# A change to a kernel

A Trainium2 kernel in Tile. Each change is traced through the code before it is run; then its result is given, and at the end why.

## The inputs

From the reference program:

~~~python
D_MODEL = 1024
BATCH = 1
SEQ = 512
DEPTH = 2
HEAD_DIM = 64
N_BRANCH = 4
BRANCH_WIDTH = D_MODEL // N_BRANCH
POOL_WINDOWS = (2, 4, 8, 16)
N_POOL_GROUPS = len(POOL_WINDOWS)
POOL_GROUP = BRANCH_WIDTH // N_POOL_GROUPS
CONV_K = 3
MOBA_HEADS = BRANCH_WIDTH // HEAD_DIM
MOBA_BLOCK = 256
MOBA_TOPK = 3
MOBA_Q_CHUNK = 64
FOX_HEADS = BRANCH_WIDTH // HEAD_DIM
FOX_Q_BLOCK = 128
D_FF = 4 * D_MODEL
ROPE_THETA = 500000.0
ROPE_DIM = HEAD_DIM // 4
ALPHA = (2 * DEPTH) ** 0.25
BETA = (8 * DEPTH) ** -0.25
LN_EPS = 1e-5
FORGET_BIAS_INIT = 2.0
IN_SPLIT_WIDTHS = (BRANCH_WIDTH,) * 10 + (FOX_HEADS, N_BRANCH * D_MODEL)
IN_WIDTH = 10 * BRANCH_WIDTH + FOX_HEADS + N_BRANCH * D_MODEL
FORGET_COL0 = 10 * BRANCH_WIDTH
kernel_name = "hybrid_parallel_pool_conv_moba_fox_block"
_drawn_inputs = setup_inputs
def setup_inputs(seed: int = 0) -> dict:
    key = jax.random.key(seed)
    ks = jax.random.split(key, 24)
    f32 = jnp.float32
    nrm = lambda k, shape, s: jax.random.normal(k, shape, f32) * s
    x = jax.random.normal(ks[0], (BATCH, SEQ, D_MODEL), f32)
    c = jax.random.normal(ks[1], (BATCH, D_MODEL), f32)
    offsets = jax.random.randint(ks[2], (BATCH, 1), 0, 1024, dtype=jnp.int32)
    positions = jnp.arange(SEQ, dtype=jnp.int32)[None, :] + offsets
    w_ada = nrm(ks[3], (DEPTH, D_MODEL, 6 * D_MODEL), D_MODEL ** -0.5)
    b_ada = nrm(ks[4], (DEPTH, 6 * D_MODEL), 0.01)
    w_in = nrm(ks[5], (DEPTH, D_MODEL, IN_WIDTH), D_MODEL ** -0.5)
    b_in_raw = nrm(ks[6], (DEPTH, IN_WIDTH), 0.01)
    forget_b = FORGET_BIAS_INIT + nrm(ks[7], (DEPTH, FOX_HEADS), 0.1)
    b_in = jnp.concatenate([b_in_raw[:, :FORGET_COL0], forget_b,
                            b_in_raw[:, FORGET_COL0 + FOX_HEADS:]], axis=-1)
    w_pool = nrm(ks[8], (DEPTH, N_POOL_GROUPS, POOL_GROUP, POOL_GROUP), POOL_GROUP ** -0.5)
    pool_scale = 1.0 + nrm(ks[9], (DEPTH, BRANCH_WIDTH), 0.02)
    conv_w = nrm(ks[10], (DEPTH, CONV_K, BRANCH_WIDTH), CONV_K ** -0.5)
    w_branch = nrm(ks[11], (DEPTH, N_BRANCH, BRANCH_WIDTH, D_MODEL), BRANCH_WIDTH ** -0.5)
    w_o = nrm(ks[12], (DEPTH, D_MODEL, D_MODEL), BETA * D_MODEL ** -0.5)
    ln1_g = 1.0 + nrm(ks[13], (DEPTH, D_MODEL), 0.02)
    ln1_b = nrm(ks[14], (DEPTH, D_MODEL), 0.02)
    w_up = nrm(ks[15], (DEPTH, D_MODEL, D_FF), D_MODEL ** -0.5)
    b_up = nrm(ks[16], (DEPTH, D_FF), 0.01)
    w_down = nrm(ks[17], (DEPTH, D_FF, D_MODEL), BETA * D_FF ** -0.5)
    ln2_g = 1.0 + nrm(ks[18], (DEPTH, D_MODEL), 0.02)
    ln2_b = nrm(ks[19], (DEPTH, D_MODEL), 0.02)
    return {"x": x, "c": c, "positions": positions, "w_ada": w_ada, "b_ada": b_ada,
            "w_in": w_in, "b_in": b_in, "w_pool": w_pool, "pool_scale": pool_scale,
            "conv_w": conv_w, "w_branch": w_branch, "w_o": w_o, "ln1_g": ln1_g, "ln1_b": ln1_b,
            "w_up": w_up, "b_up": b_up, "w_down": w_down, "ln2_g": ln2_g, "ln2_b": ln2_b}
def setup_inputs(seed=0):
    import zlib
    import numpy as np
    out = dict(_drawn_inputs(seed))
    spreads = {}
    factors = {'b_ada': 3.251, 'pool_scale': 22.263, 'b_up': 8.0}
    for name, (base, spread) in spreads.items():
        noise = np.random.default_rng([zlib.crc32(name.encode()), seed]).standard_normal(out[name].shape)
        drawn = base * np.exp(spread * noise) if base else spread * noise
        out[name] = __import__('jax').numpy.asarray(drawn.astype(out[name].dtype))
    for name, factor in factors.items():
        out[name] = (out[name] * factor).astype(out[name].dtype)
    return out
~~~

## The kernel

This version passes the check below. Parts that the changes do not touch are left out, as marked.

~~~python
from contextlib import ExitStack
import concourse.bass as bass
import concourse.tile as tile
from concourse import mybir
from concourse._compat import with_exitstack
F32 = mybir.dt.float32
F32R = mybir.dt.float32r
BF16 = mybir.dt.bfloat16
I32 = mybir.dt.int32
AF = mybir.ActivationFunctionType
ALU = mybir.AluOpType
AX = mybir.AxisListType
PSUM = bass.MemoryType.PSUM
P = 128
D = 1024
T = 512
NT = T // P
KD = D // P
DEPTH = 2
FF = 4096
ALPHA = (2 * DEPTH) ** 0.25
EPS = 1e-5
C_MASK, C_TRI, C_ROT, C_IDENT, C_ICNT, C_IW, C_INV = 0, 128, 256, 384, 512, 544, 546
NCONST = 547
UNITS = 23
RAW_BUFS = 2
WHL_BUFS = 4
WHB_BUFS = 3
AW_BUFS = 2
T2_BUFS = 5
NH = 4
MOD_ACT = 2
O_OUTER = 4
D_OUTER = 28
GROUPS = [(0, 1), (1, 1), (2, 2), (4, 2), (6, 2)]
@with_exitstack
def decoder_kernel(ctx, tc, x, c, positions, w_ada, b_ada, w_in, b_in, w_pool, pool_scale, conv_w,
                   w_branch, w_o, ln1_g, ln1_b, w_up, b_up, w_down, ln2_g, ln2_b, consts, out):
    nc = tc.nc
    V, S, G, TE = nc.vector, nc.scalar, nc.gpsimd, nc.tensor
    cp = ctx.enter_context(tc.tile_pool(name="cp", bufs=1))
    up = ctx.enter_context(tc.tile_pool(name="up", bufs=UNITS))
    wp = ctx.enter_context(tc.tile_pool(name="wp", bufs=1))
    tp = ctx.enter_context(tc.tile_pool(name="tp", bufs=T2_BUFS))
    sp = ctx.enter_context(tc.tile_pool(name="sp", bufs=6))
    pp = ctx.enter_context(tc.tile_pool(name="pp", bufs=1, space=PSUM))
    cnt = [0]
    def nm(s):
        cnt[0] += 1
        return f"{s}_{cnt[0]}"
    def unit(shape=(P, 1024), dt=F32):
        return up.tile(list(shape), dt, tag="unit", name=nm("unit"))
    def t2(n=512, dt=F32):
        return tp.tile([P, n], dt, tag="t2", name=nm("t2"))
    def small(n=1, tag="s1"):
        return sp.tile([P, n], F32, tag=tag, name=nm("s"))
    PB = {"mm": 3, "br": 1, "S": 2, "tr": 2}
    def bank(tag):
        return pp.tile([P, 512], F32, tag=tag, name=nm("ps_" + tag), bufs=PB[tag])
    def rd(ap):
        return ap.bitcast(F32)
    def split(hi, lo, src):
        S.copy(hi, src)
        V.tensor_tensor(lo, src, rd(hi), op=ALU.subtract)
    def mm3(ps, wh, wl, ah, al, first, last):
        TE.matmul(ps, wh, ah, start=first, stop=False)
        TE.matmul(ps, wh, al, start=False, stop=False)
        TE.matmul(ps, wl, ah, start=False, stop=last)
    def load(dst, src):
        ins = nc.sync.dma_start(dst, src)
        if ordered[0]:
            tc.keep_in_program_order(ins)
            ordered[1] = ins.ins.name
        else:
            tc.add_manual_dep(ins.ins, ordered[1], mybir.DependencyInfo(
                mybir.DependencyClass.NoSync, mybir.DependencyReason.DATA), reason="after the start")
        return ins
    ordered = [True, None]
    later = []
    def flush_stores():
        while later:
            G.dma_start(*later.pop(0))
    c8 = cp.tile([KD, P], F32, name="c8")
    cst = cp.tile([P, NCONST], F32, name="cst")
    S.dma_start(c8, c[0].rearrange("(r p) -> r p", p=P))
    S.dma_start(cst, consts)
    xs = [unit() for _ in range(NT)]
    for i in range(NT):
        load(xs[i], x[0, i * P:(i + 1) * P, :])
    posi = t2(dt=I32)
    G.dma_start(posi, positions.broadcast_to([P, T]))
    ident = cst[:, C_IDENT:C_IDENT + P]
    mhalf = cp.tile([P, 1], F32, name="mhalf")
    G.memset(mhalf, -0.5)
    uT = wp.tile([P, KD, 2, T], F32R, name="uT")
    HALF = [slice(0, 512), slice(512, 1024)]
    scol, ccol = cp.tile([P, KD], F32, name="scol"), cp.tile([P, KD], F32, name="ccol")
    ps = bank("tr")
    TE.transpose(ps[:, :KD], c8, ident[:KD, :KD])
    V.tensor_copy(ccol, ps[:, :KD])
    S.activation(scol, ccol, AF.Tanh, scale=0.5)
    V.tensor_scalar(scol, scol, 1.0, 0.5, op0=ALU.add, op1=ALU.mult)
    V.tensor_tensor(scol, scol, ccol, op=ALU.mult)
    def mean_rstd(xt, sums):
        nmean, rstd = small(), small()
        if len(sums) == 2:
            V.tensor_scalar(nmean, sums[0], sums[1], -1.0 / D, op0=ALU.add, op1=ALU.mult)
        else:
            V.tensor_scalar(nmean, sums[0], -1.0 / D, None, op0=ALU.mult)
        S.activation(t2(1024, BF16), xt, AF.Square, bias=nmean, accum_out=rstd)
        return nmean, rstd
    def finish_rstd(rstd):
        V.tensor_scalar(rstd, rstd, 1.0 / D, EPS, op0=ALU.mult, op1=ALU.add)
        G.tensor_tensor(rstd, rstd, mhalf, op=ALU.pow)
    for xt in xs:
        st, mv, nb = small(12, "bn"), small(2, "mv"), small()
        for h in range(2):
            V.bn_stats(st[:, 6 * h:6 * h + 6], xt[:, HALF[h]])
        V.bn_aggr(mv, st.rearrange("p (a b) -> p a b", a=2))
        rstd = small()
        V.tensor_scalar(rstd, mv[:, 1:2], EPS, None, op0=ALU.add)
        G.tensor_tensor(rstd, rstd, mhalf, op=ALU.pow)
        V.tensor_scalar(nb, mv[:, 0:1], rstd, -1.0, op0=ALU.mult, op1=ALU.mult)
        S.activation(xt, xt, AF.Identity, bias=nb, scale=rstd)
    identb = cp.tile([P, P], BF16, name="identb")
    maskb = cp.tile([P, P], BF16, name="maskb")
    tri = cp.tile([P, P], F32R, name="tri")
    rot = cp.tile([P, P], F32R, name="rot")
    ones = cp.tile([P, P], F32R, name="ones")
    V.tensor_scalar(ones, ident, 0.0, 1.0, op0=ALU.mult, op1=ALU.add)
    V.tensor_copy(identb, ident)
    V.tensor_copy(maskb, cst[:, C_MASK:C_MASK + P])
    V.tensor_copy(tri, cst[:, C_TRI:C_TRI + P])
    V.tensor_copy(rot, cst[:, C_ROT:C_ROT + P])
    B_IN, B_GATE, B_UP, B_CONV, B_PS, B_ADA = 0, 18, 50, 82, 88, 90
    ADA_ROW = {0: B_ADA, 1: B_ADA + 8, 3: B_ADA + 16, 4: B_ADA + 24}
    cols, hgate, qbias, stage = [], [], [], []
    def bias_rows(l):
        st = unit()[:, 0:P]
        stage.append(st)
        def rows(dst, src, n):
            load(st[dst:dst + n, :], src.rearrange("(r p) -> r p", p=P))
        rows(B_ADA, b_ada[l, 0:2 * D], 16)
        rows(B_ADA + 16, b_ada[l, 3 * D:5 * D], 16)
        rows(B_IN, b_in[l, 0:2304], 18)
        rows(B_GATE, b_in[l, 2564:6660], 32)
        rows(B_UP, b_up[l], 32)
        load(st[B_CONV:B_CONV + 6, :], conv_w[l].rearrange("k (t p) -> (k t) p", p=P))
        rows(B_PS, pool_scale[l], 2)
    def bias_columns(l):
        st = stage[l]
        ps = bank("tr")
        n = B_ADA + 32
        TE.transpose(ps[:, :n], st[:n], ident[:n, :n])
        cl = cp.tile([P, n], F32, name=f"cols{l}")
        V.tensor_copy(cl, ps[:, :n])
        for ch in (1, 4):
            a = cl[:, ADA_ROW[ch]:ADA_ROW[ch] + KD]
            V.tensor_scalar(a, a, 1.0, None, op0=ALU.add)
        cols.append(cl)
        hg = cp.tile([P, 32], F32, name=f"hgate{l}")
        V.tensor_scalar(hg, cl[:, B_GATE:B_GATE + 32], 0.5, None, op0=ALU.mult)
        hgate.append(hg)
        qb = cp.tile([P, 18], F32, name=f"qb{l}")
        V.tensor_scalar(qb, cl[:, 0:18], 0.125, None, op0=ALU.mult)
        qbias.append(qb)
    dp = ctx.enter_context(tc.tile_pool(name="dp", bufs=1, space=bass.MemoryType.DRAM))
    xmid = dp.tile([2, T, D], F32, name="xmid")
    csd = dp.tile([P, 2, T], F32, name="csd")
    def rotary_tables(cossin):
        COS, SIN = cossin[:, 0], cossin[:, 1]
        ang, kk = t2(), t2()
        V.tensor_copy(ang, posi)
        V.tensor_scalar(ang, ang, cst[:, C_INV:C_INV + 1], None, op0=ALU.mult)
        MAGIC = 12582912.0
        V.tensor_scalar(kk, ang, 0.15915494309189535, MAGIC, op0=ALU.mult, op1=ALU.add)
        V.tensor_scalar(kk, kk, MAGIC, None, op0=ALU.subtract)
        for part in (6.28125, 0.0019350051879882812, 3.0199159819812327e-07):
            V.scalar_tensor_tensor(ang, kk, -part, ang, op0=ALU.mult, op1=ALU.add)
        V.tensor_scalar(ang, ang, 3.1415925, -3.1415925, op0=ALU.min, op1=ALU.max)
        S.activation(SIN, ang, AF.Sin)
        S.activation(kk, ang, AF.Sin, scale=0.5)
        V.tensor_tensor(kk, kk, kk, op=ALU.mult)
        V.tensor_scalar(COS, kk, -2.0, 1.0, op0=ALU.mult, op1=ALU.add)
        G.dma_start(csd, cossin)
    adac = [[None] * 6 for _ in range(DEPTH)]
    gate_row = [[None] * 6 for _ in range(DEPTH)]
    def ada_cols(l, ch, t0, hl, n, ps, c0, act=False):
        for t in range(n):
            for a in range(2):
# ... lines 191 to 198 left out
    def ada_chunk(l, ch):
        acc = unit()
        gate = ch in (2, 5)
        if gate:
            G.memset(acc, 0.0)
            load(acc[0:1, :], b_ada[l:l + 1, ch * D:(ch + 1) * D])
        for h in range(2):
            for k in range(KD):
                aw = wp.tile([P, 512], F32, tag="aw", name=nm("aw"), bufs=AW_BUFS)
                c0 = ch * D + h * 512
                load(aw, w_ada[l, k * P:(k + 1) * P, c0:c0 + 512])
                a = acc[:, h * 512:h * 512 + 512]
                if k == 0 and not gate:
                    V.tensor_scalar(a, aw, scol[:, 0:1], None, op0=ALU.mult)
                else:
                    V.scalar_tensor_tensor(a, aw, scol[:, k:k + 1], a, op0=ALU.mult, op1=ALU.add)
                yield
        hl = [unit((P, 2, 512), F32R) for _ in range(2)]
        for h in range(2):
            split(hl[h][:, 0], hl[h][:, 1], acc[:, h * 512:h * 512 + 512])
        if gate:
            row = unit()
            for h in range(2):
                ps = bank("br")
                TE.matmul(ps, ones, hl[h][:, 0], start=True, stop=False)
                TE.matmul(ps, ones, hl[h][:, 1], start=False, stop=True)
                S.copy(row[:, h * 512:h * 512 + 512], ps)
            gate_row[l][ch] = row
        else:
            ps = bank("br")
            adac[l][ch] = cp.tile([P, KD], F32, name=f"ada{l}_{ch}")
            for h in range(2):
                ada_cols(l, ch, 4 * h, hl[h], 4, ps, 8 * h)
    pending = []
    def ada_step(n=1):
        for _ in range(n):
            while pending:
                try:
                    next(pending[0])
                    break
                except StopIteration:
                    pending.pop(0)
    def ada_flush():
        while pending:
            ada_step()
    def norm_tail(xt, grow, gb, bb, ps):
        sums = [small(), small()]
        for h in range(2):
            cs = HALF[h]
            V.tensor_tensor(ps[h], ps[h], grow[:, cs], op=ALU.mult)
            V.scalar_tensor_tensor(xt[:, cs], xt[:, cs], ALPHA, ps[h], op0=ALU.mult, op1=ALU.add,
                                   accum_out=sums[h])
        nmean, rstd = mean_rstd(xt, sums)
        t = unit()
        V.scalar_tensor_tensor(t, xt, nmean, gb, op0=ALU.add, op1=ALU.mult)
# ... lines 254 to 259 left out
        return sums
    def modulate(l, sc, sh, xt, sums, i):
        nmean, rstd = mean_rstd(xt, sums)
        finish_rstd(rstd)
        V.tensor_tensor(nmean, nmean, rstd, op=ALU.mult)
# ... lines 265 to 284 left out
    def load_raw(shape, parts, tag="raw"):
        raw = wp.tile([P] + list(shape), F32, tag=tag, name=nm(tag), bufs=RAW_BUFS)
        for dst, src in parts:
# ... lines 288 to 290 left out
    def whl(shape):
        return wp.tile([P] + list(shape), F32R, tag="whl", name=nm("whl"), bufs=WHL_BUFS)
    def kcols(w, c0, n):
        return w[:, c0:c0 + n].rearrange("(k p) m -> p k m", p=P)
    def col_weights(w, c0, n=256):
        raw = load_raw((KD, n), [(lambda r: r, kcols(w, c0, n))])
        for j in range(n // P):
            t = whl((2, KD, P))
            split(t[:, 0], t[:, 1], raw[:, :, j * P:(j + 1) * P])
            yield t
    def project(w, tiles, evac, nh):
        heads = []
        for ci, c0 in enumerate(tiles):
            for j, t in enumerate(col_weights(w, c0)):
                idx = 2 * ci + j
                if idx < nh:
                    ps = bank("mm" if idx < PB["mm"] else "br")
                    for k in range(KD):
                        mm3(ps[:, 0:256], t[:, 0, k], t[:, 1, k], uT[:, k, 0, 0:256], uT[:, k, 1, 0:256],
                            k == 0, k == KD - 1)
                    heads.append((idx, ps, t))
                    if len(heads) == nh:
                        for i2, p2, tt in heads:
                            for k in range(KD):
                                mm3(p2[:, 256:512], tt[:, 0, k], tt[:, 1, k], uT[:, k, 0, 256:512],
                                    uT[:, k, 1, 256:512], k == 0, k == KD - 1)
                            evac(i2, p2)
                else:
                    ps = bank("mm")
                    for k in range(KD):
                        mm3(ps, t[:, 0, k], t[:, 1, k], uT[:, k, 0], uT[:, k, 1], k == 0, k == KD - 1)
                    evac(idx, ps)
                if idx >= nh + 1:
                    flush_stores()
                ada_step(ada_rate[0])
    ada_rate = [2]
    def evac_split(dst, ps, bias):
        S.activation(dst[:, 0], ps, AF.Identity, bias=bias)
        V.scalar_tensor_tensor(dst[:, 1], ps, bias, rd(dst[:, 0]), op0=ALU.add, op1=ALU.subtract)
    def token_values(l, c0, n):
        w = w_in[l]
        vb = sp.tile([P, 260], F32, tag="vb", name=nm("vb"), bufs=2)
        load(vb[:, :n], b_in[l:l + 1, c0:c0 + n].broadcast_to([P, n]))
        raw = load_raw((KD, n), [(lambda r: r, kcols(w, c0, n))])
        th, tl = whl((KD, n)), whl((KD, n))
        split(th, tl, raw)
        vh, vl = unit((P, NT, 256), F32R), unit((P, NT, 256), F32R)
        z = None
        if n > 256:
            z = small(16, "z")
        for i in range(NT):
            ps = bank("mm")
            cs = slice(i * P, (i + 1) * P)
            for k in range(KD):
                mm3(ps[:, :n], uT[:, k, 0, cs], uT[:, k, 1, cs], th[:, k], tl[:, k], k == 0, k == KD - 1)
            vt = t2()
            V.tensor_tensor(vt[:, :n], ps[:, :n], vb[:, :n], op=ALU.add)
            split(vh[:, i], vl[:, i], vt[:, 0:256])
            if z is not None:
                V.tensor_copy(z[:, 4 * i:4 * i + 4], vt[:, 256:260])
        return vh, vl, z
    def attention(qs, ks, vh, vl, bias):
        ys = []
        for pr in range(2):
            y = unit((P, 2, T), F32R)
            ys.append(y)
            for hh in range(2):
                h = 2 * pr + hh
                hp = slice(64 * hh, 64 * hh + 64)
                vs = slice(P * pr, P * pr + P)
                pta = unit((P, 2, 2, 256), F32R)
                ptb = [unit((P, 4, 256), F32R) for _ in range(2)]
                pts = [[pta[:, a], ptb[a]] for a in range(2)]
                for a in range(2):
                    G.memset(rd(pts[a][0][:, 1, 0:P]), 0.0)
                    G.memset(rd(pts[a][1][:, 3, 0:P]), 0.0)
                for i in range(NT):
                    nv = P * (i + 1)
                    n = max(256, nv)
                    qc = slice(i * P, (i + 1) * P)
                    sps = bank("S")
                    TE.matmul(sps[:, :n], qs[pr][hp, 0, qc], ks[pr][hp, 0, :n], start=True, stop=False)
                    TE.matmul(sps[:, qc], identb, maskb, start=False, stop=False)
                    if bias is not None:
                        hb = slice(32 * h, 32 * h + 32)
                        TE.matmul(sps[:, :n], bias[0][hb, qc], bias[1][hb, :n], start=False, stop=False,
                                  tile_position=(32 * h, 0))
                    TE.matmul(sps[:, :n], qs[pr][hp, 0, qc], ks[pr][hp, 1, :n], start=False, stop=False)
                    TE.matmul(sps[:, :n], qs[pr][hp, 1, qc], ks[pr][hp, 0, :n], start=False, stop=True)
                    mx, sm = small(), small()
                    V.reduce_max(mx, sps[:, :nv], axis=AX.X, negate=True)
                    pr_ = t2()
                    S.activation(pr_[:, :nv], sps[:, :nv], AF.Exp, bias=mx, accum_out=sm)
                    V.reciprocal(sm, sm)
                    V.tensor_scalar(pr_[:, :nv], pr_[:, :nv], sm, None, op0=ALU.mult)
                    tps = bank("tr")
                    for j in range(i + 1):
                        TE.transpose(tps[:, j * P:(j + 1) * P], pr_[:, j * P:(j + 1) * P], ident)
                    oc = slice((i % 2) * P, (i % 2) * P + P)
                    src = tps[:, :nv].rearrange("p (j q) -> p j q", q=P)
                    split(pts[0][i // 2][:, 0:i + 1, oc], pts[1][i // 2][:, 0:i + 1, oc], src)
                av = bank("mm")
                for half in range(2):
                    nj = 2 * half + 2
                    oc = slice(256 * half, 256 * half + 256)
                    for j in range(nj):
                        mm3(av[:, oc], vh[:, j, vs], vl[:, j, vs], pts[0][half][:, j], pts[1][half][:, j],
                            j == 0, j == nj - 1)
                split(y[hp, 0], y[hp, 1], av[hp, :])
        return ys
    def forget_rows(z):
        mn, e, s, s2, acc = (small(16, "lf") for _ in range(5))
        V.tensor_scalar(mn, z, 0.0, None, op0=ALU.min)
        S.activation(e, z, AF.Abs)
        S.activation(e, e, AF.Exp, scale=-1.0)
        V.tensor_scalar(s, e, 2.0, None, op0=ALU.add)
        V.reciprocal(s, s)
        V.tensor_tensor(s, s, e, op=ALU.mult)
        V.tensor_tensor(s2, s, s, op=ALU.mult)
        V.tensor_scalar(acc, s2, 1.0 / 15, None, op0=ALU.mult)
        for q in (13, 11, 9, 7, 5, 3):
            V.scalar_tensor_tensor(acc, acc, 1.0 / q, s2, op0=ALU.add, op1=ALU.mult)
        V.scalar_tensor_tensor(acc, acc, 1.0, s, op0=ALU.add, op1=ALU.mult)
        V.scalar_tensor_tensor(acc, acc, -2.0, mn, op0=ALU.mult, op1=ALU.add)
        lh = sp.tile([P, 16], F32R, tag="lh", name=nm("lh"), bufs=2)
        ll = sp.tile([P, 16], F32R, tag="lh", name=nm("ll"), bufs=2)
        V.tensor_copy(lh, acc)
        V.tensor_tensor(ll, acc, rd(lh), op=ALU.subtract)
        ps = bank("br")
        for i in range(NT):
            for j in range(i + 1):
                for a, lx in enumerate((lh, ll)):
                    TE.matmul(ps[:, 4 * i:4 * i + 4], tri if j == i else ones, lx[:, 4 * j:4 * j + 4],
                              start=(j == 0 and a == 0), stop=(j == i and a == 1))
        cum = small(16, "lf")
        V.tensor_copy(cum, ps[:, 0:16])
        ch = sp.tile([P, 16], F32R, tag="lh", name=nm("ch"), bufs=2)
        V.tensor_copy(ch, cum)
        c4 = cum.rearrange("p (i h) -> p i h", h=4)
        h4 = rd(ch).rearrange("p (i h) -> p i h", h=4)
        stg = unit((P, 2, NT, 4, 32))
        stq, stk = stg[:, 0], stg[:, 1]
        G.memset(stg, 0.0)
        G.memset(stq[:, :, :, 2:4], 1.0)
        G.memset(stk[:, :, :, 0:2], 1.0)
        V.tensor_copy(stq[:, :, :, 0], h4)
        V.tensor_tensor(stq[:, :, :, 1], c4, h4, op=ALU.subtract)
        V.tensor_scalar(stk[:, :, :, 2], stq[:, :, :, 0], -1.0, None, op0=ALU.mult)
        V.tensor_scalar(stk[:, :, :, 3], stq[:, :, :, 1], -1.0, None, op0=ALU.mult)
        res = unit((P, 2, T), F32R)
        for a in range(2):
            ps = bank("tr")
            for i in range(NT):
                TE.transpose(ps[:, i * P:(i + 1) * P], stg[:, a, i].rearrange("p h c -> p (h c)"), ident)
            S.copy(res[:, a], ps)
        return res[:, 0], res[:, 1]
    def bcast(row):
        b = unit()
        load(b, row.broadcast_to([P, 1024]))
        return b
    def out_project(w, nk, n_outer, act, finish, g_row, b_row, xsrc):
        accs = []
        for tags in (("tr", "tr"), ("S", "S"), ("mm", "mm"), ("mm", "br")):
            accs.append([bank(t) for t in tags])
        def block(k, i, ah, al, wh, wl):
            cs = slice(i * P, (i + 1) * P)
# ... lines 457 to 459 left out
        held = []
        raw = None
# ... lines 462 to 487 left out
    def first_projection(w, tiles, evac):
        n = 2 * len(tiles)
        banks = [bank(t) for t in ("mm", "mm", "mm", "br", "S", "S")[:n]]
        adac[0][0], adac[0][1] = cp.tile([P, KD], F32, name="ada0_0"), cp.tile([P, KD], F32, name="ada0_1")
        wts = [None] * KD
        def load_ada(k0, g):
            kp = 4 // g
            aw = [unit((P, kp, 2, g * P)) for _ in range(2 * g)]
            for a, t in enumerate(aw):
                for q in range(2):
                    load(t[:, :, q], kcols(w_ada[0, kp * P * a:kp * P * (a + 1)], q * D + k0 * P, g * P))
            return aw
        def load_rows(k):
            raw = unit((P, n // 2, 256))
            a = 0
            while a < n // 2:
                b = a + 1
                while b < n // 2 and tiles[b] == tiles[b - 1] + 256:
                    b += 1
                load(raw[:, a:b].rearrange("p a m -> p (a m)"),
                     w[k * P:(k + 1) * P, tiles[a]:tiles[b - 1] + 256])
                a = b
            return raw
        def ada_first(k0, g, aw):
            kp = 4 // g
            both = unit((P, 2, 2 * g * P))
            for kk in range(KD):
                src = aw[kk // kp][:, kk % kp].rearrange("p q m -> p (q m)")
                acc = both[:, kk % 2]
                if kk < 2:
                    V.tensor_scalar(acc, src, scol[:, kk:kk + 1], None, op0=ALU.mult)
                else:
                    V.scalar_tensor_tensor(acc, src, scol[:, kk:kk + 1], acc, op0=ALU.mult, op1=ALU.add)
            V.tensor_tensor(both[:, 0], both[:, 0], both[:, 1], op=ALU.add)
            return both[:, 0]
        def ada_sums(k0, g, acc):
            hl = unit((P, 2, 2 * g * P), F32R)
            split(hl[:, 0], hl[:, 1], acc)
            ps = bank("tr")
            for q in range(2):
                ada_cols(0, q, k0, hl[:, :, q * g * P:(q + 1) * g * P], g, ps, 2 * g * q, True)
        def prepare(k, raw):
            ps = bank("tr")
            for i in range(NT):
                TE.transpose(ps[:, i * P:(i + 1) * P], xs[i][:, k * P:(k + 1) * P], ident)
            v = t2()
            S.activation(v, ps, AF.Identity, bias=adac[0][0][:, k:k + 1], scale=adac[0][1][:, k:k + 1])
            split(uT[:, k, 0], uT[:, k, 1], v)
            wts[k] = whl((2, n // 2, 256))
            split(wts[k][:, 0], wts[k][:, 1], raw)
        def products(k):
            for m in range(n):
                ms = slice((m % 2) * P, (m % 2) * P + P)
                mm3(banks[m], wts[k][:, 0, m // 2, ms], wts[k][:, 1, m // 2, ms], uT[:, k, 0], uT[:, k, 1],
                    k == 0, k == KD - 1)
        raws = [None] * KD
        def loads(k):
            raws[k] = load_rows(k)
            return load_ada(k, 1)
        aws = [loads(0)]
        bias_rows(0)
        bias_columns(0)
        aws.append(loads(1))
        accs = [ada_first(0, 1, aws[0])]
        for k in range(-2, KD):
            if 0 <= k < KD - 1:
                products(k)
            if k + 3 < KD:
                if len(aws) < min(KD, k + 5):
                    aws.append(loads(len(aws)))
                accs.append(ada_first(k + 3, 1, aws[k + 3]))
            if k + 2 < KD:
                ada_sums(k + 2, 1, accs[k + 2])
                prepare(k + 2, raws[k + 2])
        rotary_tables(cossin)
        products(KD - 1)
        for m in range(n):
            evac(m, banks[m])
    for l in range(DEPTH):
        pending += [ada_chunk(l, ch) for ch in (2, 3, 4)]
        qk = [None] * 4
        def rotary_evac(idx, ps):
            scale = 0.125 if idx < 2 else 1.0
            b = (qbias[l] if idx < 2 else cols[l])[:, 8 + idx:9 + idx]
            qf = t2()
            S.activation(qf, ps, AF.Identity, bias=b, scale=scale)
            tmp = unit((P, 2, T), F32R)
            split(tmp[:, 0], tmp[:, 1], qf)
            rp = bank("S")
            TE.matmul(rp, rot, tmp[:, 0], start=True, stop=False)
            TE.matmul(rp, rot, tmp[:, 1], start=False, stop=True)
            a = t2()
            V.tensor_tensor(a, rp, SIN, op=ALU.mult)
            V.tensor_tensor(qf, qf, COS, op=ALU.mult)
            V.tensor_tensor(qf, qf, a, op=ALU.add)
            q = unit((P, 2, T), F32R)
            split(q[:, 0], q[:, 1], qf)
            qk[idx] = q
        cossin = unit((P, 2, T))
        COS, SIN = cossin[:, 0], cossin[:, 1]
        if l:
            load(cossin, csd)
        if l == 0:
            first_projection(w_in[l], [1024, 1280], rotary_evac)
            ordered[0] = False
            bias_rows(1)
            bias_columns(1)
        else:
            project(w_in[l], [1024, 1280], rotary_evac, NH)
        vh, vl, _ = token_values(l, 1536, 256)
        y_moba = attention(qk[0:2], qk[2:4], vh, vl, None)
        cl = cols[l]
        y_pool = [None, None]
        def pool_evac(idx, ps):
            pe = t2(528)
            G.memset(pe[:, 0:16], 0.0)
            pv = pe[:, 16:528]
            S.activation(pv, ps, AF.Identity, bias=cl[:, idx:idx + 1])
            cur, w = pe, 1
            sums = {}
# ... lines 608 to 666 left out
        def gates(n, ys):
            for dp in range(4):
                raw = load_raw((KD, 256), [(lambda r: r, kcols(w_in[l], 2564 + n * D + dp * 256, 256))])
                rawb = load_raw((2, 256), [(lambda r: r, w_branch[l, n, :, dp * 256:dp * 256 + 256]
                                            .rearrange("(k p) m -> p k m", p=P))], "rawb")
                for j in range(2):
                    d = 2 * dp + j
                    t = whl((2, KD, P))
                    split(t[:, 0], t[:, 1], raw[:, :, j * P:(j + 1) * P])
                    tb = wp.tile([P, 2, 2, P], F32R, tag="whb", name=nm("whb"), bufs=WHB_BUFS)
                    split(tb[:, 0], tb[:, 1], rawb[:, :, j * P:(j + 1) * P])
                    ps = bank("mm")
                    for k in range(KD):
                        mm3(ps, t[:, 0, k], t[:, 1, k], uT[:, k, 0], uT[:, k, 1], k == 0, k == KD - 1)
                    tg = t2()
                    S.activation(tg, ps, AF.Tanh, bias=hgate[l][:, n * KD + d:n * KD + d + 1], scale=0.5)
                    bp = bank("br")
                    for k in range(2):
                        mm3(bp, tb[:, 0, k], tb[:, 1, k], ys[k][:, 0], ys[k][:, 1], k == 0, k == 1)
                    m = merged[dp][:, j]
                    if n == 0:
                        V.scalar_tensor_tensor(m, tg, 1.0, bp, op0=ALU.add, op1=ALU.mult)
                    else:
                        V.scalar_tensor_tensor(tg, tg, 1.0, bp, op0=ALU.add, op1=ALU.mult)
                        V.tensor_tensor(m, m, tg, op=ALU.add)
                    if n == 3:
                        hl = unit((P, 2, T), F32R)
                        S.activation(hl[:, 0], m, AF.Identity, scale=0.5)
                        V.scalar_tensor_tensor(hl[:, 1], m, 0.5, rd(hl[:, 0]), op0=ALU.mult, op1=ALU.subtract)
                        mhl[d] = hl
                    ada_step(ada_rate[0])
        gates(0, y_pool)
        fqk = [None] * 4
        def fox_evac(idx, ps):
            q = unit((P, 2, T), F32R)
            if idx < 2:
                qf = t2()
                S.activation(qf, ps, AF.Identity, bias=qbias[l][:, 14 + idx:15 + idx], scale=0.125)
                split(q[:, 0], q[:, 1], qf)
            else:
                evac_split(q, ps, cl[:, 14 + idx:15 + idx])
            fqk[idx] = q
        vh, vl, z = token_values(l, 2304, 260)
        cqk = forget_rows(z)
        project(w_in[l], [1792, 2048], fox_evac, 0)
        y_fox = attention(fqk[0:2], fqk[2:4], vh, vl, cqk)
        gates(1, y_conv)
        gates(2, y_moba)
        gates(3, y_fox)
        ada_flush()
        pending += [ada_chunk(l, 5)] + ([ada_chunk(l + 1, 0), ada_chunk(l + 1, 1)] if l + 1 < DEPTH else [])
        def finish1(i, xt, rows, ps):
            st = norm_tail(xt, gate_row[l][2], *rows, ps)
            later.append((xmid[0, i * P:(i + 1) * P, :], xt))
            modulate(l, 4, 3, xt, st, i)
        out_project(w_o[l], KD, O_OUTER, lambda k: (mhl[k][:, 0], mhl[k][:, 1]), finish1,
                    ln1_g[l:l + 1, :], ln1_b[l:l + 1, :], x[0] if l == 0 else xmid[1])
        hts = [unit((P, 2, T)) for _ in range(FF // P // 2)]
        def up_evac(idx, ps):
# ... lines 726 to 730 left out
        def h_hl(k):
            t = unit((P, 2, T), F32R)
            split(t[:, 0], t[:, 1], hts[k // 2][:, k % 2])
            return t[:, 0], t[:, 1]
        def finish2(i, xt, rows, ps):
            last = l + 1 == DEPTH
            st = norm_tail(xt, gate_row[l][5], *rows, ps)
# ... lines 738 to 744 left out
_INS = ["x", "c", "positions", "w_ada", "b_ada", "w_in", "b_in", "w_pool", "pool_scale", "conv_w",
# ... lines 746 to 749 left out
    cst = np.zeros((P, NCONST), np.float32)
# ... lines 751 to 760 left out
    for idx in range(2):
# ... lines 762 to 769 left out
def kernel(**inputs):
# ... lines 771 to 775 left out
    for name in _INS:
        a = np.ascontiguousarray(inputs[name])
        arrays[f"in_{name}_dram"] = a
        args.append(nc.dram_tensor(f"in_{name}_dram", a.shape, mybir.dt.from_np(a.dtype), kind="ExternalInput").ap())
    cst = _constants()
    arrays["in_consts_dram"] = cst
    args.append(nc.dram_tensor("in_consts_dram", cst.shape, F32, kind="ExternalInput").ap())
    args.append(nc.dram_tensor("out_0_dram", (1, T, D), F32, kind="ExternalOutput").ap())
# ... lines 784 to 788 left out
~~~

## The check

Each version is built for the chip and then run in the instruction-level simulator with its race detector on. The run must end, and the outputs must be finite and agree with the reference within bounds. A version can fail by a data race, a semaphore race, a deadlock, NaN or inf, wrong values, a read of memory that it has not written, or a refusal by the build. The simulator fills memory that was never written with NaN and refuses most reads of bytes that still belong to an earlier tile. Tile gives a tile its slot at its first write; tiles of one tag take their slots in the order in which the code first writes them, while other ready work may be reordered; a deadlock over slots is found when the kernel is built.

## Change 1, to the kernel above

~~~diff
--- before.py
+++ after.py
@@ -20,19 +20,25 @@
 FF = 4096
 ALPHA = (2 * DEPTH) ** 0.25
 EPS = 1e-5
-C_MASK, C_TRI, C_ROT, C_IDENT, C_ICNT, C_IW, C_INV = 0, 128, 256, 384, 512, 544, 546
+C_IDENT, C_ICNT, C_IW, C_INV, C_MASK, C_TRI, C_ROT = 0, 128, 160, 162, 163, 291, 419
 NCONST = 547
-UNITS = 23
+NKEPT = 163
+UNITS = 24
 RAW_BUFS = 2
 WHL_BUFS = 4
-WHB_BUFS = 3
+WHB_BUFS = 2
 AW_BUFS = 2
 T2_BUFS = 5
 NH = 4
+ATT_RATE = 2
+ATT_RATE2 = 2
 MOD_ACT = 2
 O_OUTER = 4
 D_OUTER = 28
 GROUPS = [(0, 1), (1, 1), (2, 2), (4, 2), (6, 2)]
+START = [(t[0], int(t[1])) for t in (
+    "x0 x1 L0 x2 x3 b0 L1 L2 N0 n1 A0 N2 n3 A1 S0 P0 L3 A2 S1 P1 M0 L4 S2 A3 P2 M1 P3 M2 S3 A4 P4 M3 P5 M4 S4 "
+    "P6 M5 P7 M6 R0 M7").split()]
 @with_exitstack
 def decoder_kernel(ctx, tc, x, c, positions, w_ada, b_ada, w_in, b_in, w_pool, pool_scale, conv_w,
                    w_branch, w_o, ln1_g, ln1_b, w_up, b_up, w_down, ln2_g, ln2_b, consts, out):
@@ -81,12 +87,11 @@
         while later:
             G.dma_start(*later.pop(0))
     c8 = cp.tile([KD, P], F32, name="c8")
-    cst = cp.tile([P, NCONST], F32, name="cst")
+    cst = cp.tile([P, NKEPT], F32, name="cst")
+    cst2 = t2()[:, 0:NCONST - NKEPT]
     S.dma_start(c8, c[0].rearrange("(r p) -> r p", p=P))
-    S.dma_start(cst, consts)
-    xs = [unit() for _ in range(NT)]
-    for i in range(NT):
-        load(xs[i], x[0, i * P:(i + 1) * P, :])
+    S.dma_start(cst, consts[:, 0:NKEPT])
+    S.dma_start(cst2, consts[:, NKEPT:NCONST])
     posi = t2(dt=I32)
     G.dma_start(posi, positions.broadcast_to([P, T]))
     ident = cst[:, C_IDENT:C_IDENT + P]
@@ -112,15 +117,22 @@
     def finish_rstd(rstd):
         V.tensor_scalar(rstd, rstd, 1.0 / D, EPS, op0=ALU.mult, op1=ALU.add)
         G.tensor_tensor(rstd, rstd, mhalf, op=ALU.pow)
-    for xt in xs:
-        st, mv, nb = small(12, "bn"), small(2, "mv"), small()
-        for h in range(2):
-            V.bn_stats(st[:, 6 * h:6 * h + 6], xt[:, HALF[h]])
-        V.bn_aggr(mv, st.rearrange("p (a b) -> p a b", a=2))
-        rstd = small()
-        V.tensor_scalar(rstd, mv[:, 1:2], EPS, None, op0=ALU.add)
-        G.tensor_tensor(rstd, rstd, mhalf, op=ALU.pow)
-        V.tensor_scalar(nb, mv[:, 0:1], rstd, -1.0, op0=ALU.mult, op1=ALU.mult)
+    def normalize(xt, by_act):
+        nb = small()
+        if by_act:
+            s0 = small()
+            S.activation(t2(1024, BF16), xt, AF.Identity, accum_out=s0)
+            nmean, rstd = mean_rstd(xt, [s0])
+            finish_rstd(rstd)
+            V.tensor_tensor(nb, nmean, rstd, op=ALU.mult)
+        else:
+            st, mv, rstd = small(12, "bn"), small(2, "mv"), small()
+            for h in range(2):
+                V.bn_stats(st[:, 6 * h:6 * h + 6], xt[:, HALF[h]])
+            V.bn_aggr(mv, st.rearrange("p (a b) -> p a b", a=2))
+            V.tensor_scalar(rstd, mv[:, 1:2], EPS, None, op0=ALU.add)
+            G.tensor_tensor(rstd, rstd, mhalf, op=ALU.pow)
+            V.tensor_scalar(nb, mv[:, 0:1], rstd, -1.0, op0=ALU.mult, op1=ALU.mult)
         S.activation(xt, xt, AF.Identity, bias=nb, scale=rstd)
     identb = cp.tile([P, P], BF16, name="identb")
     maskb = cp.tile([P, P], BF16, name="maskb")
@@ -128,10 +140,12 @@
     rot = cp.tile([P, P], F32R, name="rot")
     ones = cp.tile([P, P], F32R, name="ones")
     V.tensor_scalar(ones, ident, 0.0, 1.0, op0=ALU.mult, op1=ALU.add)
+    ones32 = cp.tile([P, 2], F32, name="ones32")
+    V.tensor_copy(ones32, rd(ones[:, 0:2]))
     V.tensor_copy(identb, ident)
-    V.tensor_copy(maskb, cst[:, C_MASK:C_MASK + P])
-    V.tensor_copy(tri, cst[:, C_TRI:C_TRI + P])
-    V.tensor_copy(rot, cst[:, C_ROT:C_ROT + P])
+    V.tensor_copy(maskb, cst2[:, C_MASK - NKEPT:C_MASK - NKEPT + P])
+    V.tensor_copy(tri, cst2[:, C_TRI - NKEPT:C_TRI - NKEPT + P])
+    V.tensor_copy(rot, cst2[:, C_ROT - NKEPT:C_ROT - NKEPT + P])
     B_IN, B_GATE, B_UP, B_CONV, B_PS, B_ADA = 0, 18, 50, 82, 88, 90
     ADA_ROW = {0: B_ADA, 1: B_ADA + 8, 3: B_ADA + 16, 4: B_ADA + 24}
     cols, hgate, qbias, stage = [], [], [], []
@@ -241,6 +255,21 @@
     def ada_flush():
         while pending:
             ada_step()
+    between = []
+    debt = [0.0]
+    def between_step(rate):
+        debt[0] += rate
+        while debt[0] >= 1.0:
+            debt[0] -= 1.0
+            while between:
+                try:
+                    next(between[0])
+                    break
+                except StopIteration:
+                    between.pop(0)
+    def between_flush():
+        while between:
+            between_step(1)
     def norm_tail(xt, grow, gb, bb, ps):
         sums = [small(), small()]
         for h in range(2):
@@ -323,6 +352,7 @@
                 if idx >= nh + 1:
                     flush_stores()
                 ada_step(ada_rate[0])
+                between_step(ATT_RATE)
     ada_rate = [2]
     def evac_split(dst, ps, bias):
         S.activation(dst[:, 0], ps, AF.Identity, bias=bias)
@@ -349,56 +379,72 @@
             if z is not None:
                 V.tensor_copy(z[:, 4 * i:4 * i + 4], vt[:, 256:260])
         return vh, vl, z
-    def attention(qs, ks, vh, vl, bias):
-        ys = []
+    def attention(qs, ks, vh, vl, bias, ys):
+        def logits(pr, hh, i):
+            h = 2 * pr + hh
+            hp = slice(64 * hh, 64 * hh + 64)
+            nv = P * (i + 1)
+            n = max(256, nv)
+            qc = slice(i * P, (i + 1) * P)
+            sps = bank("S")
+            TE.matmul(sps[:, :n], qs[pr][hp, 0, qc], ks[pr][hp, 0, :n], start=True, stop=False)
+            TE.matmul(sps[:, qc], identb, maskb, start=False, stop=False)
+            if bias is not None:
+                hb = slice(32 * h, 32 * h + 32)
+                TE.matmul(sps[:, :n], bias[0][hb, qc], bias[1][hb, :n], start=False, stop=False,
+                          tile_position=(32 * h, 0))
+            TE.matmul(sps[:, :n], qs[pr][hp, 0, qc], ks[pr][hp, 1, :n], start=False, stop=False)
+            TE.matmul(sps[:, :n], qs[pr][hp, 1, qc], ks[pr][hp, 0, :n], start=False, stop=True)
+            mx, sm = small(), small()
+            V.reduce_max(mx, sps[:, :nv], axis=AX.X, negate=True)
+            pr_ = t2()
+            S.activation(pr_[:, :nv], sps[:, :nv], AF.Exp, bias=mx, accum_out=sm)
+            V.reciprocal(sm, sm)
+            V.tensor_scalar(pr_[:, :nv], pr_[:, :nv], sm, None, op0=ALU.mult)
+            return pr_
+        def transpose(pts, i, pr_):
+            nv = P * (i + 1)
+            tps = bank("tr")
+            for j in range(i + 1):
+                TE.transpose(tps[:, j * P:(j + 1) * P], pr_[:, j * P:(j + 1) * P], ident)
+            oc = slice((i % 2) * P, (i % 2) * P + P)
+            src = tps[:, :nv].rearrange("p (j q) -> p j q", q=P)
+            split(pts[0][:, 0:i + 1, oc], pts[1][:, 0:i + 1, oc], src)
+        def values(pr, hh, half, pts, av):
+            nj = 2 * half + 2
+            vs = slice(P * pr, P * pr + P)
+            hp = slice(64 * hh, 64 * hh + 64)
+            oc = slice(256 * half, 256 * half + 256)
+            for j in range(nj):
+                mm3(av[:, oc], vh[:, j, vs], vl[:, j, vs], pts[0][:, j], pts[1][:, j], j == 0, j == nj - 1)
+            if half:
+                split(ys[pr][hp, 0], ys[pr][hp, 1], av[hp, :])
+        todo = []
         for pr in range(2):
-            y = unit((P, 2, T), F32R)
-            ys.append(y)
+            ys[pr] = unit((P, 2, T), F32R)
             for hh in range(2):
-                h = 2 * pr + hh
-                hp = slice(64 * hh, 64 * hh + 64)
-                vs = slice(P * pr, P * pr + P)
-                pta = unit((P, 2, 2, 256), F32R)
-                ptb = [unit((P, 4, 256), F32R) for _ in range(2)]
-                pts = [[pta[:, a], ptb[a]] for a in range(2)]
-                for a in range(2):
-                    G.memset(rd(pts[a][0][:, 1, 0:P]), 0.0)
-                    G.memset(rd(pts[a][1][:, 3, 0:P]), 0.0)
-                for i in range(NT):
-                    nv = P * (i + 1)
-                    n = max(256, nv)
-                    qc = slice(i * P, (i + 1) * P)
-                    sps = bank("S")
-                    TE.matmul(sps[:, :n], qs[pr][hp, 0, qc], ks[pr][hp, 0, :n], start=True, stop=False)
-                    TE.matmul(sps[:, qc], identb, maskb, start=False, stop=False)
-                    if bias is not None:
-                        hb = slice(32 * h, 32 * h + 32)
-                        TE.matmul(sps[:, :n], bias[0][hb, qc], bias[1][hb, :n], start=False, stop=False,
-                                  tile_position=(32 * h, 0))
-                    TE.matmul(sps[:, :n], qs[pr][hp, 0, qc], ks[pr][hp, 1, :n], start=False, stop=False)
-                    TE.matmul(sps[:, :n], qs[pr][hp, 1, qc], ks[pr][hp, 0, :n], start=False, stop=True)
-                    mx, sm = small(), small()
-                    V.reduce_max(mx, sps[:, :nv], axis=AX.X, negate=True)
-                    pr_ = t2()
-                    S.activation(pr_[:, :nv], sps[:, :nv], AF.Exp, bias=mx, accum_out=sm)
-                    V.reciprocal(sm, sm)
-                    V.tensor_scalar(pr_[:, :nv], pr_[:, :nv], sm, None, op0=ALU.mult)
-                    tps = bank("tr")
-                    for j in range(i + 1):
-                        TE.transpose(tps[:, j * P:(j + 1) * P], pr_[:, j * P:(j + 1) * P], ident)
-                    oc = slice((i % 2) * P, (i % 2) * P + P)
-                    src = tps[:, :nv].rearrange("p (j q) -> p j q", q=P)
-                    split(pts[0][i // 2][:, 0:i + 1, oc], pts[1][i // 2][:, 0:i + 1, oc], src)
-                av = bank("mm")
+                av = None
                 for half in range(2):
-                    nj = 2 * half + 2
-                    oc = slice(256 * half, 256 * half + 256)
-                    for j in range(nj):
-                        mm3(av[:, oc], vh[:, j, vs], vl[:, j, vs], pts[0][half][:, j], pts[1][half][:, j],
-                            j == 0, j == nj - 1)
-                split(y[hp, 0], y[hp, 1], av[hp, :])
-        return ys
-    def forget_rows(z):
+                    if half:
+                        pts = [unit((P, 4, 256), F32R) for _ in range(2)]
+                    else:
+                        pta = unit((P, 2, 2, 256), F32R)
+                        pts = [pta[:, 0], pta[:, 1]]
+                    for a in range(2):
+                        G.memset(rd(pts[a][:, 2 * half + 1, 0:P]), 0.0)
+                    for i in (2 * half, 2 * half + 1):
+                        pr_ = logits(pr, hh, i)
+                        while todo:
+                            todo.pop(0)()
+                        todo.append(lambda pts=pts, i=i, pr_=pr_: transpose(pts, i, pr_))
+                        if i % 2:
+                            if not half:
+                                av = bank("mm")
+                            todo.append(lambda pr=pr, hh=hh, half=half, pts=pts, av=av: values(pr, hh, half, pts, av))
+                        yield
+        while todo:
+            todo.pop(0)()
+    def forget_rows(z, cqk):
         mn, e, s, s2, acc = (small(16, "lf") for _ in range(5))
         V.tensor_scalar(mn, z, 0.0, None, op0=ALU.min)
         S.activation(e, z, AF.Abs)
@@ -416,7 +462,8 @@
         ll = sp.tile([P, 16], F32R, tag="lh", name=nm("ll"), bufs=2)
         V.tensor_copy(lh, acc)
         V.tensor_tensor(ll, acc, rd(lh), op=ALU.subtract)
-        ps = bank("br")
+        yield
+        ps = bank("S")
         for i in range(NT):
             for j in range(i + 1):
                 for a, lx in enumerate((lh, ll)):
@@ -437,13 +484,15 @@
         V.tensor_tensor(stq[:, :, :, 1], c4, h4, op=ALU.subtract)
         V.tensor_scalar(stk[:, :, :, 2], stq[:, :, :, 0], -1.0, None, op0=ALU.mult)
         V.tensor_scalar(stk[:, :, :, 3], stq[:, :, :, 1], -1.0, None, op0=ALU.mult)
+        yield
         res = unit((P, 2, T), F32R)
         for a in range(2):
             ps = bank("tr")
             for i in range(NT):
                 TE.transpose(ps[:, i * P:(i + 1) * P], stg[:, a, i].rearrange("p h c -> p (h c)"), ident)
             S.copy(res[:, a], ps)
-        return res[:, 0], res[:, 1]
+            cqk[a] = res[:, a]
+            yield
     def bcast(row):
         b = unit()
         load(b, row.broadcast_to([P, 1024]))
@@ -521,11 +570,17 @@
             V.tensor_tensor(both[:, 0], both[:, 0], both[:, 1], op=ALU.add)
             return both[:, 0]
         def ada_sums(k0, g, acc):
-            hl = unit((P, 2, 2 * g * P), F32R)
-            split(hl[:, 0], hl[:, 1], acc)
             ps = bank("tr")
             for q in range(2):
-                ada_cols(0, q, k0, hl[:, :, q * g * P:(q + 1) * g * P], g, ps, 2 * g * q, True)
+                for t in range(g):
+                    m = q * g + t
+                    TE.matmul(ps[:, 2 * m:2 * m + 2], acc[:, m * P:(m + 1) * P], ones32, start=True, stop=True)
+                b = cols[0][:, ADA_ROW[q] + k0:ADA_ROW[q] + k0 + g]
+                src = ps[:, 2 * q * g:2 * (q + 1) * g].rearrange("p (t a) -> p t a", a=2)[:, :, 0]
+                if g == 1:
+                    S.activation(adac[0][q][:, k0:k0 + 1], src, AF.Identity, bias=b)
+                else:
+                    V.tensor_tensor(adac[0][q][:, k0:k0 + g], src, b, op=ALU.add)
         def prepare(k, raw):
             ps = bank("tr")
             for i in range(NT):
@@ -540,28 +595,42 @@
                 ms = slice((m % 2) * P, (m % 2) * P + P)
                 mm3(banks[m], wts[k][:, 0, m // 2, ms], wts[k][:, 1, m // 2, ms], uT[:, k, 0], uT[:, k, 1],
                     k == 0, k == KD - 1)
-        raws = [None] * KD
-        def loads(k):
-            raws[k] = load_rows(k)
-            return load_ada(k, 1)
-        aws = [loads(0)]
-        bias_rows(0)
-        bias_columns(0)
-        aws.append(loads(1))
-        accs = [ada_first(0, 1, aws[0])]
-        for k in range(-2, KD):
-            if 0 <= k < KD - 1:
-                products(k)
-            if k + 3 < KD:
-                if len(aws) < min(KD, k + 5):
-                    aws.append(loads(len(aws)))
-                accs.append(ada_first(k + 3, 1, aws[k + 3]))
-            if k + 2 < KD:
-                ada_sums(k + 2, 1, accs[k + 2])
-                prepare(k + 2, raws[k + 2])
-        rotary_tables(cossin)
-        products(KD - 1)
-        for m in range(n):
+        raws, aws, accs = [None] * KD, [], []
+        def loads(gi):
+            k0, g = GROUPS[gi]
+            for k in range(k0, k0 + g):
+                raws[k] = load_rows(k)
+            aws.append(load_ada(k0, g))
+        def first(gi):
+            accs.append(ada_first(*GROUPS[gi], aws[gi]))
+        def load_x(i):
+            load(xs[i], x[0, i * P:(i + 1) * P, :])
+        xs = [unit() for _ in range(NT)]
+        for step in START:
+            f, i = step
+            if f == "x":
+                load_x(i)
+            elif f == "L":
+                loads(i)
+            elif f == "n":
+                normalize(xs[i], False)
+            elif f == "N":
+                normalize(xs[i], True)
+            elif f == "A":
+                first(i)
+            elif f == "S":
+                ada_sums(*GROUPS[i], accs[i])
+            elif f == "b":
+                bias_rows(0)
+                bias_columns(0)
+            elif f == "P":
+                prepare(i, raws[i])
+            elif f == "M":
+                products(i)
+            elif f == "R":
+                rotary_tables(cossin())
+        ordered[0] = False
+        for m in (4, 5, 0, 1, 2, 3):
             evac(m, banks[m])
     for l in range(DEPTH):
         pending += [ada_chunk(l, ch) for ch in (2, 3, 4)]
@@ -577,25 +646,43 @@
             TE.matmul(rp, rot, tmp[:, 0], start=True, stop=False)
             TE.matmul(rp, rot, tmp[:, 1], start=False, stop=True)
             a = t2()
+            COS, SIN = cs_[0][:, 0], cs_[0][:, 1]
             V.tensor_tensor(a, rp, SIN, op=ALU.mult)
             V.tensor_tensor(qf, qf, COS, op=ALU.mult)
             V.tensor_tensor(qf, qf, a, op=ALU.add)
             q = unit((P, 2, T), F32R)
             split(q[:, 0], q[:, 1], qf)
             qk[idx] = q
-        cossin = unit((P, 2, T))
-        COS, SIN = cossin[:, 0], cossin[:, 1]
+        fqk = [None] * 4
+        def fox_evac(idx, ps):
+            q = unit((P, 2, T), F32R)
+            if idx < 2:
+                qf = t2()
+                S.activation(qf, ps, AF.Identity, bias=qbias[l][:, 14 + idx:15 + idx], scale=0.125)
+                split(q[:, 0], q[:, 1], qf)
+            else:
+                evac_split(q, ps, cl[:, 14 + idx:15 + idx])
+            fqk[idx] = q
+        def first_evac(idx, ps):
+            if idx < 4:
+                rotary_evac(idx, ps)
+            else:
+                fox_evac(idx - 4, ps)
+        cs_ = []
+        def cossin():
+            cs_.append(unit((P, 2, T)))
+            return cs_[0]
         if l:
-            load(cossin, csd)
+            load(cossin(), csd)
         if l == 0:
-            first_projection(w_in[l], [1024, 1280], rotary_evac)
-            ordered[0] = False
+            first_projection(w_in[l], [1024, 1280, 1792], first_evac)
             bias_rows(1)
             bias_columns(1)
         else:
-            project(w_in[l], [1024, 1280], rotary_evac, NH)
+            project(w_in[l], [1024, 1280, 1792], first_evac, NH)
         vh, vl, _ = token_values(l, 1536, 256)
-        y_moba = attention(qk[0:2], qk[2:4], vh, vl, None)
+        y_moba, y_fox = [None, None], [None, None]
+        between.append(attention(qk[0:2], qk[2:4], vh, vl, None, y_moba))
         cl = cols[l]
         y_pool = [None, None]
         def pool_evac(idx, ps):
@@ -695,23 +782,18 @@
                         V.scalar_tensor_tensor(hl[:, 1], m, 0.5, rd(hl[:, 0]), op0=ALU.mult, op1=ALU.subtract)
                         mhl[d] = hl
                     ada_step(ada_rate[0])
+                    between_step(ATT_RATE2)
+        between_flush()
+        vh, vl, z = token_values(l, 2304, 260)
+        cqk = [None, None]
+        between.append(forget_rows(z, cqk))
         gates(0, y_pool)
-        fqk = [None] * 4
-        def fox_evac(idx, ps):
-            q = unit((P, 2, T), F32R)
-            if idx < 2:
-                qf = t2()
-                S.activation(qf, ps, AF.Identity, bias=qbias[l][:, 14 + idx:15 + idx], scale=0.125)
-                split(q[:, 0], q[:, 1], qf)
-            else:
-                evac_split(q, ps, cl[:, 14 + idx:15 + idx])
-            fqk[idx] = q
-        vh, vl, z = token_values(l, 2304, 260)
-        cqk = forget_rows(z)
-        project(w_in[l], [1792, 2048], fox_evac, 0)
-        y_fox = attention(fqk[0:2], fqk[2:4], vh, vl, cqk)
+        between_flush()
+        project(w_in[l], [2048], lambda i, ps: fox_evac(i + 2, ps), 0)
+        between.append(attention(fqk[0:2], fqk[2:4], vh, vl, cqk, y_fox))
         gates(1, y_conv)
         gates(2, y_moba)
+        between_flush()
         gates(3, y_fox)
         ada_flush()
         pending += [ada_chunk(l, 5)] + ([ada_chunk(l + 1, 0), ada_chunk(l + 1, 1)] if l + 1 < DEPTH else [])
~~~

### Trace

1. Hunks, in order.
- Constants: `C_*` offsets reordered, `NKEPT = 163`, `UNITS` 23→24, `WHB_BUFS` 3→2, new `START` list.
- `cst` shrinks to 163 columns, `cst2` takes a `t2` slot; the x loads move.
- `normalize(xt, by_act)` replaces the bn loop; tags `s1`, `t2`, `bn`, `mv`.
- `ones32` is new; `maskb`, `tri`, `rot` are read from `cst2`.
- `between`, `between_step`, `between_flush` are new; `between_step` is called in `project` and `gates`.
- `attention` becomes a generator with deferred `transpose` and `values`; banks `S`, `tr`, `mm`.
- `forget_rows` becomes a generator; bank `br`→`S`; results go to `cqk`.
- `ada_sums` uses fp32 matmuls against `ones32`.
- `first_projection` runs `START` with 6 banks and evacuates in the order (4, 5, 0, 1, 2, 3).
- `fox_evac` moves up; `first_evac`, `cs_` and `cossin()` are new; tile 1792 moves to the first projection.
- End of layer: the order of fox values, gates and attention changes.

2. Constants. Ident 0..127, ICNT 128..159, IW 160..161, INV 162, so 163 are kept. Mask 163, tri 291, rot 419..546. `cst2` is 384 wide and read at 0, 128 and 256, all in bounds. `_constants`, `ada_cols`, `pool_evac`, `conv_evac`, `out_project` and part of `load_raw` are partly left out and are not judged.

3. `START`. x0..x3 precede N0, n1, N2, n3, which precede P0. `b0` writes `cols[0]` before S0 reads it. Each `Lg` precedes `Ag`, and each `Ag` precedes `Sg`. P(k) needs column k of `adac`: S0→P0, S1→P1, S2→P2 and P3, S3→P4 and P5, S4→P6 and P7, each as listed. M(k) follows P(k). P4 needs the `whl` slot of `wts[0]`, freed by M0, which is earlier; P7 needs M3, also earlier. `R0` fills `cs_[0]` before `rotary_evac` reads it.

4. Shapes. With g=2, `kp=2` and there are 4 `aw` tiles of (P,2,2,256), 1024 floats each; `both` is (P,2,512). `load_rows`: tiles 1024 and 1280 merge (a=0, b=2), 1792 loads alone, into (P,3,256). `wts[k]` holds 1536 elements, under the 2080 of `whl((KD,260))`. `ada_sums` with g=2 writes ps columns 0..7 as four separate start/stop groups and reads 0,2 then 4,6. The Trainium skill, "PSUM — Partial Sum Buffer", states that a first matmul clears bits and not data, so earlier columns survive. Both operands are F32, and `ones32` is written before S0.

5. Unit slots at the start. After L2: 4 xs, 1 stage, 4 raws, 8 aw = 17. A0 adds one and frees two (16); A1 gives 15; S0, P0 give 13; L3 adds 6 (19); A2 peaks at 20 and leaves 16; S1, P1 give 14; L4 gives 20. That stays under 24.

6. Evacuation order. `rp = bank("S")` needs a slot held by `banks[4]` or `banks[5]`. Those are evacuated first through `fox_evac`, so the slot wait has no cycle. In layer 1 `project` uses only `mm` and `br` for outputs, so `S` is free.

7. What does `fox_evac` read when called from `first_evac`? `first_evac` passes `idx - 4`, which is 0 or 1, so only the branch `idx < 2` runs, with `qbias[l][:, 14:16]` (column 1792 = row 14). `cl` is read only for idx 2 and 3, in `project(w_in[l], [2048], ...)`, after `cl = cols[l]`; rows 16, 17 match column 2048. Neither a missing name nor the previous layer's `cl` is reached.

8. The interleaved `av` bank. `av = bank("mm")` is created at i=1, and its first write comes one step later in `values(half=0)`. It stays live until `values(half=1)`, run in the step for the next head's i=0: three steps. The next `av` is first written after that release, so one `av` is live at a time. In `gates` each trip takes one `mm` bank, read by Tanh before `between_step`. In `project` with nh=0 each bank is evacuated before the step. That leaves at most two of three banks in use in program order. Each half starts its own group with `j == 0` after the previous group has stopped, in disjoint columns.

9. Can attention run inside the heads phase? `between` is empty during the first projection in both layers, since the layer ends after `between_flush()`. The `nh` of the pool and conv projections is in left-out lines.

10. `t2` slots, 5. One `pr_` is held across a yield. `gates` needs `tg` only. `logits` allocates a second `pr_` and then frees the first through `todo`. In `pool_evac` the count of live `t2` tiles is partly unprinted, so the room for one extra cannot be totalled. At the start `cst2` is freed by three copies, `posi` lives until R0, and the rest are short-lived.

11. Written bytes in `pts`. Half 0: i=0 writes block 0, columns 0:128; i=1 writes blocks 0..1, columns 128:256; the memset covers block 1, columns 0:128. Half 1: i=2 writes blocks 0..2, i=3 blocks 0..3, and the memset covers block 3. All bytes read by `values` are written. Lambdas bind `pts`, `i`, `av` by default arguments. The 17th `next` drains `todo`, reached by `between_step` or `between_flush`.

12. Readers of deferred results. `y_moba` is flushed before the fox `token_values`. The generator bound `vh`, `vl` as arguments, so rebinding is harmless. `cqk` is filled by the flush after `gates(0)`. `y_fox` gets 16 steps in `gates(1)` and its tail in the first step of `gates(2)`, before `gates(3)`.

13. `forget_rows` slots. Five `lf` tiles plus `cum` make 6 of 6. `ch` takes an `lh` slot after the cumulative matmuls read `lh`. Its `S` and `tr` banks are written and read within one step, and `gates` uses neither.

14. Unit peak in `gates(1)`. fqk 4, vh/vl 2, res 1, y_conv 2, y_moba 2, merged 4, y_fox up to 2, pts up to 3 (old pair plus new `pta`): 20. The ada tiles add the gate row, `acc`, and `hl` 2. `ada_chunk` takes 16 steps plus its tail, at rate 2: 4 steps in the [2048] project, 16 in `gates(0)`, and more in the pool and conv projections. Row 1 + acc 1 + hl 2 gives at most 24, and y_fox[1] appears only once fqk[0] and fqk[2] are freed, which lowers the peak by one. In layer 1 the same holds. It fits, narrowly. During MoBA: qk 4, fqk 2, v 2, y 2, pts 3, pool and conv up to about 6, ada 4 is near 23, with parts unprinted.

15. Space. Per partition: +4096 bytes (unit), −2048 (`whb`), −1536 (`cst`), +32 (`ones32`, padded), a net growth near 544 bytes. The total cannot be formed from the printed lines.

16. `WHB_BUFS = 2`. Each `tb` is read by its own `bp` matmuls within the trip, so the next allocation waits on earlier work only.

17. Forecast. No certain fault was found in the printed lines. The possible ones, ranked: no space from the 544 bytes, then a slot deadlock in `unit` or `t2` while attention is interleaved. The riskiest new access is `av` held across other `mm` users, closed by `split(ys[pr][hp, 0], ys[pr][hp, 1], av[hp, :])` running before the next `av` is written. A pass is expected.

Verdict before the run: it passes the check (chance of passing: 66 in 100).

### Result

The version passed the check.

## Why change 1 passed

A near version deadlocked:

~~~text
DeadlockException: Deadlock detected!
Tile aw_177_984 (needed by I-985, InstDMACopy from kernel.py::76) is waiting for a slot of tag 'aw' of pool 'wp' (bufs=2); all of that tag's slots are held by aw_150_879, aw_151_882.
Tile vb_1168_7279 (needed by I-7280, InstDMACopy from kernel.py::76) is waiting for a slot of tag 'vb' of pool 'sp' (bufs=2); all of that tag's slots are held by vb_123_687, vb_306_1593.
Tile whb_360_1916 (needed by I-1917, InstTensorCopy from kernel.py::69) is waiting for a slot of tag 'whb' of pool 'wp' (bufs=2); all of that tag's slots are held by whb_324_1731, whb_348_1852.
[cut]
~~~

From that version to this one:

~~~diff
--- before.py
+++ after.py
@@ -631,5 +631,5 @@
                 rotary_tables(cossin())
         ordered[0] = False
-        for m in range(n):
+        for m in (4, 5, 0, 1, 2, 3):
             evac(m, banks[m])
     for l in range(DEPTH):
~~~

The tight place is the end of `first_projection`. With tile 1792 added, `n` is 6 and `banks` takes `("mm", "mm", "mm", "br", "S", "S")`, so both `S` slots (`PB` gives 2) hold projection results. `rotary_evac` needs `rp = bank("S")`. Before the change `n` was 4 and `S` stayed free.

`for m in (4, 5, 0, 1, 2, 3):` keeps it right: `fox_evac` reads both `S` banks first.

With `range(n)` the cycle is as follows. `rp` waits for `banks[4]` or `banks[5]`. Each is read only by `S.activation(qf, ps, ...)` in `fox_evac`, the first write of a `t2` tile. That write cannot be pulled ahead of `a = t2()` in `rotary_evac`, whose first write `V.tensor_tensor(a, rp, SIN, op=ALU.mult)` reads `rp`. The deciding rule is the check's: tiles of one tag are first written in code order. The bank counts come from the code.

The printed message names only `aw`, `vb` and `whb` waits and is cut before any `S` line. These are likely stalls behind the cycle: for example, the TensorE readers of `whb_324_1731` need work that follows the evacuation. The order line is the only difference between the two versions.

On a chip. No chip run of this version is shown, and a pass in the simulator leaves that open.

The trace in hindsight. Step 6 decided it, though it omitted the `t2` write order that closes the cycle, and step 17 named `av` as the riskiest access instead.

False steps:
- Step 5, "1 stage ... = 17": the stage tile's last reader is the transpose in `b0`, before `L1`, so 16 are live after `L2`, and each later count is one lower.
- Step 12, "`cqk` is filled by the flush": `forget_rows` has four yields, consumed at rate 2 in the first two trips of `gates(0, y_pool)`.

Steps 9, 10, 14 and 15 rested on left-out lines. The result settles them for the build: the 544 extra bytes fit, and neither `unit` nor `t2` deadlocks.

To carry over. When a change lets long-lived accumulators fill every slot of a PSUM tag, check whether any evacuation routine allocates from that tag, and that the holders are read earlier in code order. Reordering cannot rescue it when the freeing instruction first-writes a tile whose tag has an earlier tile waiting on the blocked bank.
